# A change to a kernel

A Trainium2 kernel in raw Bass. Each change is traced through the code before it is run; then its result is given, and at the end why.

## The inputs

From the reference program:

~~~python
D_MODEL = 1024
BATCH = 1
SEQ = 512
DEPTH = 1
NSA_HEADS = 8
NSA_KV_GROUPS = 2
NSA_HEAD_DIM = 64
CMP_BLOCK = 32
CMP_STRIDE = 16
CMP_HIDDEN = 128
SEL_BLOCK = 64
SEL_TOPK = 8
WINDOW = 512
Q_BLOCK = 128
GLA_HEADS = 4
GLA_DK = 64
GLA_DV = 128
GLA_CHUNK = 64
GLA_LOWRANK = 16
GLA_TAU = 16.0
D_FF = 2816
EPS = 1e-6
NEG_INF = -1e30
FORCE = 1e9
NSA_Q_W = NSA_HEADS * NSA_HEAD_DIM
NSA_KV_W = NSA_KV_GROUPS * NSA_HEAD_DIM
GLA_K_W = GLA_HEADS * GLA_DK
GLA_V_W = GLA_HEADS * GLA_DV
D_MIX = NSA_Q_W + GLA_V_W
IN_SPLITS = (NSA_Q_W, NSA_KV_W, NSA_KV_W, NSA_KV_W, NSA_KV_W, NSA_KV_W, NSA_KV_W, NSA_HEADS * 3, GLA_K_W, GLA_K_W, GLA_V_W, GLA_V_W, GLA_LOWRANK)
D_IN_PROJ = sum(IN_SPLITS)
D_POOL = D_MODEL
POOL_GROUPS = 4
POOL_GROUP_DIM = D_POOL // POOL_GROUPS
POOL_WINDOWS = (2, 4, 8, 16)
D_MLSTM = D_MODEL
MLSTM_HEADS = 4
HEAD_DIM = D_MLSTM // MLSTM_HEADS
N_DIRS = 2
CONV_WIDTH = 5
CHUNK = 128
N_BRANCHES = 2
NEG_INIT = -1e30
_drawn_inputs = setup_inputs
def setup_inputs(seed=0):
    out = dict(first_inputs(seed))
    for name, value in second_inputs(seed + 1).items():
        if name != "x":
            out[name + "_2"] = value
    return out
def setup_inputs(seed=0):
    import zlib
    import numpy as np
    out = dict(_drawn_inputs(seed))
    spreads = {}
    factors = {'ffn1_norm': 3.915,
     'nsa_pe_k': 64.0,
     'nsa_pe_v': 32.961,
     'gla_norm': 21.793,
     'ffn2_norm': 5.996,
     'conv_qk_b_2': 8.0,
     'b_igate_2': 51.494,
     'nsa_w1_k': 5.354,
     'nsa_w2_k': 5.082}
    for name, (base, spread) in spreads.items():
        noise = np.random.default_rng([zlib.crc32(name.encode()), seed]).standard_normal(out[name].shape)
        drawn = base * np.exp(spread * noise) if base else spread * noise
        out[name] = __import__('jax').numpy.asarray(drawn.astype(out[name].dtype))
    for name, factor in factors.items():
        out[name] = (out[name] * factor).astype(out[name].dtype)
    return out
~~~

## The kernel

This version passes the check below. Parts that the changes do not touch are left out, as marked.

~~~python
from contextlib import ExitStack
import concourse.bass as bass
import numpy as np
from concourse import mybir
F32 = mybir.dt.float32
F32R = mybir.dt.float32r
I32 = mybir.dt.int32
ALU = mybir.AluOpType
ACT = mybir.ActivationFunctionType
AX = mybir.AxisListType
P = 128
T = 512
D = 1024
DC = D // P
TT = T // P
# ... lines 16 to 19 left out
NH, NG, DH = 8, 2, 64
HPG = NH // NG
CMP_BLOCK, CMP_STRIDE, CMP_HID = 32, 16, 128
NCMP = (T - CMP_BLOCK) // CMP_STRIDE + 1
NC32 = NCMP + 1
GH, GDK, GDV, GC = 4, 64, 128, 64
# ... lines 26 to 28 left out
VW = MD + 1
# ... lines 30 to 32 left out
MT_KC, MT_VC, MT_GATE, MT_GK, MT_GQ, MT_Q, MT_VS, MT_VW, MT_KS, MT_KW, MT_GR, MT_GV = (
    0, 1, 2, 3, 5, 7, 11, 12, 13, 14, 15, 19)
MTILES = 23
def kept(t):
    return t if t < MT_Q else t - HPG
RING = 3
POOL_ADDS = 4
PV_BANK = 4
# ... lines 41 to 47 stand in the diff
U_PROJ = U_FFN1 + FFN_UNITS
U_MIXOUT = U_PROJ + MTILES
U_FFN2 = U_MIXOUT + DC
V_UNITS = DC // 2
# ... lines 52 to 82 left out
        self.engine, self.sem, self.n, self.offset = engine, sem, 0, 0
# ... lines 84 to 88 left out
        self.offset, self.per, self.first = i * per, per, self.n
# ... lines 90 to 92 left out
def build(nc, dram, out):
    with ExitStack() as ctx:
        def sb(name, shape, dt=F32, scope=ctx):
            return scope.enter_context(nc.sbuf_tensor(name, shape, dt))
        def sem(name):
            return ctx.enter_context(nc.semaphore(name))
        ps = ctx.enter_context(nc.psum_tensor("ps", [P, 8, T], F32))
# ... lines 100 to 121 left out
        ident, ones = c_("ident"), c_("ones")
# ... lines 123 to 131 left out
        mixer = ExitStack()
        own = ExitStack()
        queries = sb("queries", [P, HPG, T], F32, own)
        own.close()
        o_hi = sb("o_hi", [P, HPG, T], F32R, mixer)
        own = ExitStack()
        cbias = sb("cbias", [P, TT * NH * NC32], F32, own)
        own.close()
        o_lo = sb("o_lo", [P, HPG, T], F32R, mixer)
        own = ExitStack()
        w1 = sb("w1", [P, 2, CMP_BLOCK // 2, CMP_HID], F32, own)
        own.close()
        pc_t = sb("pc_t", [P, NH, T], F32, mixer)
        third_t = pc_t[:, 4:4 + NG, :]
        gel_four, pc_t = pc_t[:, NG, 0:NG * HPG * NC32].rearrange("p (g n) -> p g n", g=NG), pc_t[:, 0:NG, :]
        own = ExitStack()
        gtmp = sb("gtmp", [P, 8, T], F32, own)
        own.close()
# ... lines 150 to 155 stand in the diff
        gel = sb("gel", [P, 2, NG * NC32], F32, mixer)
        kc_t = sb("kc_t", [P, NC32], F32, mixer)
# ... lines 158 to 165 stand in the diff
        state = sb("state", [P, 2, 2, GDV], F32, mixer)
        mixer.close()
        second = ExitStack()
        n_hi = sb("n_hi", [P, DC, T], F32R, second)
# ... lines 170 to 206 left out
        prob = scr[:, 0:2 * RING, :]
        def turned(m, g):
            return third_t[:, g, :] if m % 3 == 2 else prob_t[:, 2 * (m % 3) + g, :]
        def tile_(t):
            return proj[:, kept(t), :]
# ... lines 212 to 236 left out
        score_ready, neg_done, exp_done = sem("score_ready"), sem("neg_done"), sem("exp_done")
        prob_done, turn_ready, prob_t_done = sem("prob_done"), sem("turn_ready"), sem("prob_t_done")
        pv_done, oc_done = sem("pv_done"), sem("oc_done")
        o_hi_done, o_lo_done = sem("o_hi_done"), sem("o_lo_done")
# ... lines 241 to 243 left out
        kst_copied, gv_copied = sem("kst_copied"), sem("gv_copied")
        a_ready, a_done, a_used, i_used = sem("a_ready"), sem("a_done"), sem("a_used"), sem("i_used")
        add_ready, state_done = sem("add_ready"), sem("state_done")
        gsq_done, grms_done = sem("gsq_done"), sem("grms_done")
        grstd_done, o_copied, go_scaled = sem("grstd_done"), sem("o_copied"), sem("go_scaled")
        rl_done = sem("rl_done")
# ... lines 250 to 268 left out
        down_done = sem("down_done")
        silu_done = sem("silu_done")
        hid_done, hid_hi_done, hid_lo_done = sem("hid_done"), sem("hid_hi_done"), sem("hid_lo_done")
        x_done = sem("x_done")
# ... lines 273 to 281 stand in the diff
        row_args, row_exp = sem("row_args"), sem("row_exp")
        edge_done, edge_exp = sem("edge_done"), sem("edge_exp")
        tokrow_ready, tokrow_done = sem("tokrow_ready"), sem("tokrow_done")
        ev_done = sem("ev_done")
# ... lines 286 to 366 left out
        def _(pool):
# ... lines 368 to 382 left out
            for tt in range(TT):
                own = o_tok[:, tt, :].rearrange("p (h d) -> p h d", h=GH)
                pool.wait_ge(o_copied, tt + 1)
# ... lines 386 to 392 left out
            for n in range(POOL_ADDS):
                pool.wait_ge(sum_done, n + 1)
                nc.gpsimd.tensor_tensor(sum_piece(n), sum_piece(n), x_piece(n), ALU.add).then_inc(x_out_pool, 1)
        @block.tensor
        def _(pe):
# ... lines 398 to 448 left out
            def spread_columns(bank, columns):
                for q in range(TT):
                    mm = nc.tensor.matmul(ps[:, bank, q * P:(q + 1) * P], columns[:, q:q + 1].to_broadcast([P, P]),
                                          ident, start=True, stop=True)
# ... lines 453 to 575 left out
            def compressed_heads():
                pe.wait_ge(gate_done, 1)
                pe.wait_ge(gel_done, 2 + NG)
# ... lines 579 to 592 left out
            def compressed_scores():
                pe.wait_ge(proj_done, 2 + MT_Q + HPG)
# ... lines 595 to 604 left out
            def turn_values():
                for b, t in enumerate((MT_VS, MT_VW)):
                    pe.wait_ge(proj_done, 2 + t + 1)
                    for tt in range(TT):
                        at = slice(tt * P, (tt + 1) * P)
                        mm = nc.tensor.transpose(ps[:, 4 + b, at], tile_(t)[:, at], ident)
                    mm.then_inc(tok_ready, 1)
            def turn_compressed():
                pe.wait_ge(cprob_done, 1)
                pe.wait_ge(tok_done, 2)
                for g in range(NG):
                    for qt in range(TT):
                        four = c_score[:, qt, g * HPG:(g + 1) * HPG, :].rearrange("p h n -> p (h n)")
                        mm = nc.tensor.transpose(ps[:, 4 + g, qt * P:(qt + 1) * P], four, ident)
                    mm.then_inc(cmp_pe, 1)
            def turn_linear_values(h):
                pe.wait_ge(proj_done, 2 + MT_GV + h + 1)
                for tt in range(TT):
# ... lines 623 to 662 stand in the diff
                                                  pc_t[r, g, :], start=False, stop=True, skip_group_check=True)
# ... lines 664 to 670 stand in the diff
                        mm = nc.tensor.matmul(ps[:, HALF_BANK + half, m * P:(m + 1) * P], k_in[r, m, tok], q_in[r, m, tok],
# ... lines 672 to 679 stand in the diff
                        at = n % 2 * 2 * GDV + m * GDV
                        mm = nc.tensor.matmul(ps[r, ADD_BANK, at:at + GDV],
                                              kst_tok[ck, tt, m * P + half * GDK:m * P + (half + 1) * GDK],
                                              gv_tok[ck, tt, h * GDV:(h + 1) * GDV], start=True, stop=True,
                                              skip_group_check=True)
                    mm.then_inc(add_ready, 1)
                def linear_intra(tt):
                    pe.wait_ge(a_done, tt + 1)
                    for h, m, half in HEADS_OF:
                        at = O_AT + m * P
                        mm = nc.tensor.matmul(ps[:, HALF_BANK + half, at:at + P], intra[:, half, m, :],
                                              gv_tok[:, tt, h * GDV:(h + 1) * GDV], start=(m == 0), stop=False, skip_group_check=True)
                    mm.then_inc(i_used, 1)
                def linear_inter(n):
                    if n:
                        pe.wait_ge(state_done, n)
                        for h, m, half in HEADS_OF:
                            r = slice(half * GDK, (half + 1) * GDK)
                            ck, at = slice(n % 2 * GC, (n % 2 + 1) * GC), O_AT + m * P
                            mm = nc.tensor.matmul(ps[ck, HALF_BANK + half, at:at + P], q_in[r, m, n * GC:(n + 1) * GC],
                                                  state[r, m, n % 2, :], start=False, stop=False,
                                                  skip_group_check=True)
                        mm.then_inc(a_used, 1)
                def linear_turn(tt):
                    pe.wait_ge(go_scaled, tt + 1)
                    if tt == TT - 1:
                        pe.wait_ge(go_done, 1)
                    for h, m, half in HEADS_OF:
# ... lines 708 to 749 stand in the diff
                def __getitem__(self, at):
                    return (self.first if at[1] < HPG else self.second)[at]
            def to_stream(u0, n, hi, lo, ready):
                def two(i, chunks=None):
                    for j in range(2):
                        pe.wait_ge(x_done, DC * n + 2 * i + j - 1)
                        tile_unit(unit(u0 + j, 2, i), 2 + j, hi, lo, chunks if j == 0 else None, first=HPG)
# ... lines 757 to 798 left out
            def mlstm(h, units=True, core=True):
# ... lines 800 to 834 left out
                def step(n):
# ... lines 836 to 967 left out
        def _(act):
            def head(un):
                u, turn, slot = un
                act.wait_ge(raw_full[slot], 16 * (turn + 1))
                act.wait_ge(unit_done, u - 1)
                nc.scalar.activation(w_hi[:, slot, :], w_raw[:, slot, :], ACT.Copy).then_inc(w_hi_done, 1)
# ... lines 974 to 984 left out
            def raw_head(n, c, gain):
# ... lines 986 to 989 left out
                nc.scalar.activation(h_hi[:, c, :], x[:, c, :], ACT.Copy, scale=weight(gain, c)).then_inc(raw_hi_done, 1)
            def root(n):
                act.wait_ge(ssq_done, n + 1)
                nc.scalar.activation(r_col[:, :], ps[:, 0, 0:TT], ACT.Sqrt, scale=1.0 / D, bias=c_("eps")).then_inc(rms_done, 1)
            def root_row(n):
                act.wait_ge(spread_done, n + 1)
                nc.scalar.activation(r_row[:, :], ps[:, 6 if n == 3 else 1, :], ACT.Copy).then_inc(r_row_done, 1)
            def root_of_both():
                act.wait_ge(ssq_done, 4)
                nc.scalar.activation(x_col[:, :], ps[:, 5, 0:TT], ACT.Sqrt, scale=1.0 / D, bias=c_("eps")).then_inc(rms_done, 1)
                act.wait_ge(mean_done, 1)
                nc.scalar.activation(r_col[:, :], g_col[:, 0:TT], ACT.Sqrt, scale=1.0 / D, bias=c_("eps")).then_inc(rms_done, 1)
            def stream_head(c):
                act.wait_ge(hn_done, c + 1)
                nc.scalar.activation(n_hi[:, c, :], ps[:, STREAM_BANKS[c % 2], :], ACT.Copy).then_inc(hn_hi_done, 1)
            def ffn(u0, n, norm_of, gain):
                def pair(i, first=False):
                    for f in range(2):
# ... lines 1008 to 1019 left out
                        nc.scalar.activation(hid_hi[:, bass.ds(2 * i + f, 1), :].rearrange("p a t -> p (a t)"),
                                             hid[:, f, :], ACT.Copy).then_inc(hid_hi_done, 1)
# ... lines 1022 to 1044 left out
            def project():
# ... lines 1046 to 1056 left out
                def linear_gate(u):
                    act.wait_ge(proj_done, 2 + u + 1)
                    nc.scalar.activation(tile_(u), tile_(u), ACT.Silu).then_inc(gr_done, 1)
                for u in range(MTILES):
# ... lines 1061 to 1073 left out
                    elif u == 9:
# ... lines 1075 to 1079 left out
                        for g in range(NG):
                            own = gel[:, 1, g * NCMP:g * NCMP + NC32].unsqueeze(1).to_broadcast([P, HPG, NC32])
                            nc.scalar.activation(gel_four[:, g, :].rearrange("p (j n) -> p j n", j=HPG), own, ACT.Copy
                                                 ).then_inc(gel_done, 1)
                    elif u == 14:
                        act.wait_ge(cexp_ready, 1)
                        flat = c_score.rearrange("p q h n -> p (q h n)")
                        nc.scalar.activation(flat, flat, ACT.Exp).then_inc(cexp_done, 1)
                    elif u == 18:
                        act.wait_ge(cmp_pe, 6)
                        nc.scalar.activation(pc_t[:, 1, :], ps[:, 5, :], ACT.Copy).then_inc(pct_done[1], 1)
# ... lines 1091 to 1097 left out
            def linear_values(h):
                act.wait_ge(gv_turned, h + 1)
                nc.scalar.activation(gv_tok[:, :, h * GDV:(h + 1) * GDV],
                                     ps[:, GV_BANKS[h], :].rearrange("p (q d) -> p q d", q=TT), ACT.Copy
                                     ).then_inc(gv_copied, 1)
            def duplicate():
                act.wait_ge(proj_done, 2 + 2)
                for s in range(2):
                    for g in range(NG):
                        for half in range(2):
                            act.dma_start(dup[half * DH:(half + 1) * DH, 2 * s + g, :],
                                          tile_(MT_KC + s)[g * DH:(g + 1) * DH]).then_inc(dup_in, 16)
            def decay_arguments():
                for m in range(2):
                    act.wait_ge(z_ready, m + 1)
                    nc.scalar.activation(gtmp[:, 4 * m, :], ps[:, 6 + m, :], ACT.Identity, bias=p_("b_a", m, m + 1))
                    link(nc.scalar.activation(gtmp[:, 4 * m + 1, :], ps[:, 6 + m, :], ACT.Abs, bias=p_("b_a", m, m + 1)))
            def logarithms():
                for m in range(2):
                    link(nc.scalar.activation(gtmp[:, 4 * m + 2, :], gtmp[:, 4 * m + 1, :], ACT.Exp, scale=-1.0))
                for m in range(2):
                    nc.scalar.activation(gtmp[:, 4 * m + 1, :], gtmp[:, 4 * m + 2, :], ACT.Ln, bias=c_("one")
                                         ).then_inc(gln_done, 1)
            def decays(m):
                b = gtmp[:, 4 * m + 3, :]
                act.wait_ge(b_done, m + 1)
                nc.scalar.activation(decay[:, m, :], b, ACT.Exp, scale=1.0 / 16).then_inc(eb_done, 1)
                nc.scalar.activation(gtmp[:, 4 * m + 1, :], b, ACT.Exp, scale=-1.0 / 16).then_inc(eb_done, 1)
# ... lines 1126 to 1147 stand in the diff
                def linear_squares(tt):
                    act.wait_ge(a_used, 2 * tt + 1)
                    for h, m, half in HEADS_OF:
                        k, at = 2 * half + m, O_AT + m * P
                        nc.scalar.activation(square_junk[:, k * P:(k + 1) * P], ps[:, HALF_BANK + half, at:at + P], ACT.Square,
                                             accum_out=g_col[:, tt * GH + k:tt * GH + k + 1]).then_inc(gsq_done, 1)
                def linear_root():
                    act.wait_ge(gsq_done, GH * TT)
                    nc.scalar.activation(g_col[:, :], g_col[:, :], ACT.Sqrt, scale=1.0 / GDV, bias=c_("eps")
                                         ).then_inc(grms_done, 1)
# ... lines 1158 to 1178 stand in the diff
                head_of(HPG - 1)
            def to_stream(u0, n, gain):
                for c in range(DC - 1):
                    head(unit(u0 + c + 2))
                    if c < HPG:
# ... lines 1184 to 1186 left out
                for c in range(HPG, DC):
# ... lines 1188 to 1190 left out
            def take_values(half):
                act.wait_ge(unit_done, U_VALUES[half] + V_UNITS)
                for tt in range(TT):
                    nc.scalar.activation(values_out_of(tt, half), ps[:, tt, :].rearrange("p (h d) -> p h d", h=2), ACT.Copy,
                                         scale=r_col[:, tt:tt + 1]).then_inc(values_out, 1)
# ... lines 1196 to 1218 left out
            def scale_x(c):
                nc.scalar.activation(x[:, c, :], x[:, c, :], ACT.Copy, scale=p_("g_final", c, c + 1)).then_inc(xg_done, 1)
            def gate_logarithms():
# ... lines 1222 to 1226 left out
                nc.scalar.activation(rows_of[1], rows_of[2], ACT.Ln, bias=c_("one")).then_inc(row_l, 1)
            def row_exponentials():
                act.wait_ge(edge_done, 1)
                nc.scalar.activation(edge[:, 4, :], edge[:, 4, :], ACT.Exp).then_inc(edge_exp, 1)
# ... lines 1231 to 1235 left out
                nc.scalar.activation(row_i[0:64, :], raw_i, ACT.Copy).then_inc(row_exp, 1)
            def mlstm(h, units=True, core=True):
# ... lines 1238 to 1251 left out
                def centre(j):
# ... lines 1253 to 1256 left out
                    nc.scalar.activation(scr[:, 2 + j % 2, :], ps[:, head_bank(j, core), :], ACT.Copy,
                                         scale=p_("conv_w")[:, bass.ds(at, 1)])
# ... lines 1259 to 1271 left out
                def decays(d):
                    act.wait_ge(dlog_done, 2 * p + d + 1)
                    nc.scalar.activation(d_mat[:, d, :], d_mat[:, d, :], ACT.Exp).then_inc(dexp_done, 1)
# ... lines 1275 to 1284 left out
                def y_head():
                    for e in range(2):
                        act.wait_ge(y_done, Y_FREE + 2 * p + e + 1)
                        nc.scalar.activation(y_hi[:, bass.ds(2 * p + e, 1), :].rearrange("p a t -> p (a t)"),
                                             yb[:, e, :], ACT.Copy).then_inc(y_hi_done, 1)
                before = {1: [lambda: decays(0), lambda: decays(1)], 6: [squared, root], HEAD_UNITS: [y_head]}
                for j in range(HEAD_UNITS + 1):
# ... lines 1292 to 1300 left out
                    for i in () if units else GATE_B_AT_ACT[j]:
# ... lines 1302 to 1305 left out
                        nc.scalar.activation(merged[:, i, :], ps[:, i % 2, :], ACT.Sigmoid,
                                             bias=p_("b_merge", DC + i, DC + i + 1)).then_inc(ev_done, 1)
# ... lines 1308 to 1311 left out
            def merge_a():
                with act.Fori(0, DC // 2) as i:
                    for j in range(2):
# ... lines 1315 to 1317 left out
                        nc.scalar.activation(gate[:, j, :], ps[:, 4 + 2 * j, :], ACT.Sigmoid,
                                             bias=p_("b_merge")[:, bass.ds(2 * i + j, 1)]).then_inc(mg_sig, 1)
# ... lines 1320 to 1322 left out
                        nc.scalar.activation(m_hi[:, at, :], merged[:, at, :], ACT.Copy).then_inc(m_hi_done, 1)
            def pooled():
                act.wait_ge(mg_done, DC + 2)
                act.dma_start(inv_count[:, :, :].rearrange("p w t -> p (w t)"), dram["inv_count"]).then_inc(inv_in, 16)
                def pool_head(c):
                    act.wait_ge(pool_done, c + 1)
                    nc.scalar.activation(y_hi[:, c, :], scr[:, c, :], ACT.Copy).then_inc(y_hi_done, 1)
                for j in range(DC):
# ... lines 1331 to 1336 left out
                    nc.scalar.activation(u_pad[:, j % 2, 8:8 + T], ps[:, 2 + j % 2, :], ACT.Copy).then_inc(ev_done, 1)
# ... lines 1338 to 1351 left out
                for n in range(2):
                    head(unit(U_MIX2 + n + 2))
                    for c in range(4 * n, 4 * n + 4):
                        act.wait_ge(y_done, Y_FREE + 2 * MH + c + 1)
                        nc.scalar.activation(y_hi[:, c, :], scr[:, c, :], ACT.Copy).then_inc(y_hi_done, 1)
            def output():
# ... lines 1358 to 1360 left out
                for tt in range(TT - 1):
                    act.wait_ge(out_done, tt + 1)
                    nc.scalar.activation(merged[:, 2 * (tt % 2):2 * (tt % 2) + 2, :], ps[:, 2 * tt:2 * tt + 2, :], ACT.Square,
                                         accum_out=g_col[:, tt:tt + 1]).then_inc(osq_done, 1)
# ... lines 1365 to 1367 left out
                for half in range(2):
                    act.wait_ge(out_done, TT + half)
                    nc.scalar.activation(merged[:, 2 + half, :], ps[:, 2 * TT - 2 + half, :], ACT.Square,
                                         accum_out=g_col[:, TT - 1 + half:TT + half]).then_inc(osq_done, 1)
                    act.wait_ge(osq_done, TT + half)
                    if half == 0:
                        nc.scalar.activation(g_col[:, TT - 1:TT], g_col[:, TT - 1:TT], ACT.Identity, scale=1.0 / D,
                                             bias=c_("eps")).then_inc(half_done, 1)
# ... lines 1376 to 1383 left out
            def first_head(u):
                act.wait_ge(raw_full[u], 16)
                nc.scalar.activation(w_hi[:, u, :], w_raw[:, u, :], ACT.Copy).then_inc(w_hi_done, 1)
# ... lines 1387 to 1413 left out
        def _(dve):
# ... lines 1415 to 1431 left out
            def inverse(n):
                dve.wait_ge(rms_done, n + 1)
                nc.vector.reciprocal(r_col[:, :], r_col[:, :]).then_inc(rstd_done, 1)
# ... lines 1435 to 1443 left out
            def ffn(u0, n, norm_of, gain):
# ... lines 1445 to 1464 left out
                for half in range(2):
                    for d in range(4 * half, 4 * half + 4):
# ... lines 1467 to 1470 left out
                        nc.vector.scalar_tensor_tensor(x[:, d, :], ps[:, d, :], 0.5, x[:, d, :],
                                                       ALU.mult, ALU.add).then_inc(x_done, 1)
# ... lines 1473 to 1488 left out
            def beside_projections():
# ... lines 1490 to 1508 left out
                for m in range(2):
# ... lines 1510 to 1512 left out
                    nc.vector.tensor_tensor_scan(s[3], c_("keep"), s[2], 0.0, ALU.mult, ALU.add).then_inc(b_done, 1)
# ... lines 1514 to 1563 left out
                chain.link(nc.vector.reciprocal(c_max[:, :], c_sum[:, :]))
                g0 = gate_tok[:, :, :].rearrange("p q (h b) -> p (q h) b", b=3)[:, :, 0]
# ... lines 1566 to 1571 left out
                nc.vector.tensor_copy(pc_t[:, 0, :], ps[:, 4, :]).then_inc(pct_done[0], 1)
                take(19, 21)
                biases(0)
                negative(0)
# ... lines 1576 to 1610 stand in the diff
                                            ALU.subtract).then_inc(o_lo_done, 1)
                def linear_mask(tt):
                    dve.wait_ge(a_ready, tt + 1)
                    if tt:
                        dve.wait_ge(i_used, tt)
                    nc.vector.copy_predicated(intra[:, :, :, :],
# ... lines 1617 to 1623 stand in the diff
                        dve.wait_ge(a_used, n - 1)
                    for m in range(2):
                        at = n % 2 * 2 * GDV + m * GDV
                        new, add = state[:, m, (n + 1) % 2, :], ps[:, ADD_BANK, at:at + GDV]
                        if n == 0:
                            ins = nc.vector.tensor_copy(new, add)
                        else:
                            end = n * GC + GC - 1
                            ins = nc.vector.scalar_tensor_tensor(new, state[:, m, n % 2, :], decay[:, m, end:end + 1], add,
                                                                 ALU.mult, ALU.add)
                    ins.then_inc(state_done, 1)
                def linear_copy(tt):
                    dve.wait_ge(gsq_done, GH * (tt + 1))
                    nc.vector.tensor_copy(o_tok[:, tt, :].rearrange("p (e d) -> p e d", e=2),
                                          ps[:, HALF_BANK:HALF_BANK + 2, O_AT:T]).then_inc(o_copied, 1)
                def linear_out(tt):
                    dve.wait_ge(go_turned, tt + 1)
                    dve.wait_ge(gr_done, GH)
# ... lines 1642 to 1677 stand in the diff
                    dve.wait_ge(unit_done, u0 + c + 1)
                    nc.vector.tensor_tensor(x[:, c, :], ps[:, 2 + c % 2, :], x[:, c, :], ALU.add).then_inc(x_done, 1)
                    if c < HPG:
                        raw_tail(n, c, gain)
                    if 1 <= c < DC - 1:
                        add_square(n, c)
                for c in range(HPG, DC):
# ... lines 1685 to 1762 left out
            def mlstm(h, units=True, core=True):
# ... lines 1764 to 1815 left out
                def step(n):
                    s, d = STEPS[n]
                    c = chunk_of(s, d)
                    if s < NCH - 1:
# ... lines 1820 to 1823 left out
                        for e in range(2):
                            new, add = c_state[:, d, e, :], ps[:, add_bank(n) + e, 0:VW]
# ... lines 1826 to 1842 left out
                def roots():
                    dve.wait_ge(hrms_done, p + 1)
                    nc.vector.reciprocal(r_col[:, :], r_col[:, :]).then_inc(hrstd_done, 1)
# ... lines 1846 to 1893 left out
            def merge_a():
                with dve.Fori(0, DC // 2) as i:
                    chain.enter(i, 2)
                    for j in range(2):
# ... lines 1898 to 1902 left out
                        nc.vector.tensor_tensor(m, m, gate[:, j, :], ALU.add).then_inc(mg_done, 1)
# ... lines 1904 to 1907 left out
            def pooled():
# ... lines 1909 to 1911 left out
                def tail(c, first):
                    dve.wait_ge(y_hi_done, first + c + 1)
                    nc.vector.tensor_tensor(y_lo[:, c, :], scr[:, c, :], y_hi[:, c, :].bitcast(F32), ALU.subtract
                                            ).then_inc(y_lo_done, 1)
                for c in range(DC):
# ... lines 1917 to 1920 left out
                    src, span, turn = u, 1, 0
                    while span < w:
# ... lines 1923 to 1925 left out
                        src, span, turn = dst, 2 * span, 1 - turn
# ... lines 1927 to 1959 left out
            dve.sem_inc(o_lo_done, 1)
# ... lines 1961 to 1991 left out
        at, width = CONSTS[name]
# ... lines 1993 to 2066 left out
        at, width = PARAMS[name]
# ... lines 2068 to 2105 left out
~~~

## The check

Each version is built for the chip and then run in the instruction-level simulator with its race detector on. The run must end, and the outputs must be finite and agree with the reference within bounds. A version can fail by a data race, a semaphore race, a deadlock, NaN or inf, wrong values, a read of memory that it has not written, or a refusal by the build. The simulator fills memory that was never written with NaN and refuses most reads of bytes that still belong to an earlier tile.

## Change 1, to the kernel above

~~~diff
--- before.py
+++ after.py
@@ -41,7 +41,8 @@
 HALF_BANK, ADD_BANK = 5, 7
 O_AT = 2 * P
 GO_BANKS = (6, 7, 5, 6)
-LIN_SLOTS = 6
+LIN_SLOTS = 3
+GO_SLOT = 15
 GV_BANKS = (5, 7, 6, 4)
 FFN_UNITS = 2 * FT + FT
 U_FFN1 = 0
@@ -150,6 +151,7 @@
         prob_t = sb("prob_t", [P, 4, T], F32, mixer)
         bias = sb("bias", [P, NG, T], F32, mixer)
         beyond = sb("beyond", [P, 2, T], F32, mixer)
+        nmax, psum_l = beyond[:, 0, 0:4 * RING], beyond[:, 1, 0:4 * RING]
         proj = sb("proj", [P, MTILES - HPG, T], F32, mixer)
         v_tok = sb("v_tok", [P, TT, 2, NG * DH], F32, mixer)
         gate_tok = sb("gate_tok", [P, TT, 3 * NH], F32, mixer)
@@ -158,8 +160,6 @@
         vc_tok = sb("vc_tok", [P, NG, DH], F32, mixer)
         c_max = sb("c_max", [P, TT * NH], F32, mixer)
         c_sum = sb("c_sum", [P, TT * NH], F32, mixer)
-        nmax = sb("nmax", [P, 2 * RING], F32, mixer)
-        psum_l = sb("psum_l", [P, 2 * RING], F32, mixer)
         decay = sb("decay", [P, 2, T], F32, mixer)
         gv_tok = sb("gv_tok", [P, TT, GH * GDV], F32, mixer)
         intra = sb("intra", [P, 2, 2, P], F32, mixer)
@@ -273,9 +273,21 @@
         dve_chain = sem("dve_chain")
         act_chain = sem("act_chain")
         out_sem = sem("out_sem")
-        PAIRS = [(j, b, qt) for j in range(HPG) for b in range(2) for qt in range(TT)]
-        NPAIR = len(PAIRS)
-        PER_J = NPAIR // HPG
+        BATCH_PARTS = [((0, 3),), ((0, 0), (0, 2)), ((0, 1), (1, 1)), ((1, 0), (1, 2)), ((1, 3),)]
+        PER_J = len(BATCH_PARTS)
+        NBATCH = HPG * PER_J
+        def parts_of(n):
+            at, found = 0, []
+            for i, (b, qt) in enumerate(BATCH_PARTS[n % PER_J]):
+                w = (qt + 1) * P
+                found.append((i, b, qt, at, w))
+                at += w
+            assert at == T
+            return n // PER_J, found
+        def parts_before(n):
+            return sum(len(BATCH_PARTS[k % PER_J]) for k in range(n))
+        def column(n, i, g):
+            return 4 * (n % RING) + 2 * i + g
         HEADS_OF = [(h, h // 2, h % 2) for h in range(GH)]
         x_out, x_out_pool = sem("x_out"), sem("x_out_pool")
         rows_in, row_l = sem("rows_in"), sem("row_l")
@@ -623,40 +635,41 @@
                     at = slice(tt * P, (tt + 1) * P)
                     mm = nc.tensor.transpose(ps[:, GV_BANKS[h], at], tile_(MT_GV + h)[:, at], ident)
                 mm.then_inc(gv_turned, 1)
-            def scores(m):
-                j, b, qt = PAIRS[m]
-                w = (qt + 1) * P
-                for g in range(NG):
-                    r = slice(g * DH, (g + 1) * DH)
-                    if m >= 1:
-                        pe.wait_ge(neg_done, 2 * m - 1 + g)
-                    nc.tensor.matmul(ps[:, g, 0:w], queries[r, j, qt * P:(qt + 1) * P],
-                                     tile_((MT_KS, MT_KW)[b])[r, 0:w], start=True, stop=True
-                                     ).then_inc(score_ready, 1)
+            def scores(n):
+                j, parts = parts_of(n)
+                for i, b, qt, at, w in parts:
+                    for g in range(NG):
+                        r = slice(g * DH, (g + 1) * DH)
+                        if n >= 1 and i == 0:
+                            pe.wait_ge(neg_done, 2 * parts_before(n) - 1 + g)
+                        nc.tensor.matmul(ps[:, g, at:at + w], queries[r, j, qt * P:(qt + 1) * P],
+                                         tile_((MT_KS, MT_KW)[b])[r, 0:w], start=True, stop=True
+                                         ).then_inc(score_ready, 1)
             def attention():
-                def turn(m):
-                    j, b, qt = PAIRS[m]
+                def turn(n):
                     for g in range(NG):
-                        pe.wait_ge(prob_done, 2 * m + g + 1)
-                        if m >= 1:
-                            pe.wait_ge(prob_t_done, 2 * m - 1 + g)
+                        pe.wait_ge(prob_done, 2 * parts_before(n + 1) - 1 + g)
+                        if n >= 1:
+                            pe.wait_ge(prob_t_done, 2 * n - 1 + g)
+                        for kt in range(TT):
+                            at = slice(kt * P, (kt + 1) * P)
+                            mm = nc.tensor.transpose(ps[:, 2 + g, at], prob[:, 2 * (n % RING) + g, at], ident)
+                        mm.then_inc(turn_ready, 1)
+                def values(n):
+                    j, parts = parts_of(n)
+                    if n % PER_J == 0:
+                        pe.wait_ge(o_lo_done, j + 1)
+                    pe.wait_ge(prob_t_done, 2 * n + 2)
+                    for i, b, qt, first, w in parts:
                         for kt in range(qt + 1):
-                            at = slice(kt * P, (kt + 1) * P)
-                            mm = nc.tensor.transpose(ps[:, 2 + g, at], prob[:, 2 * (m % RING) + g, at], ident)
-                        mm.then_inc(turn_ready, 1)
-                def values(m):
-                    j, b, qt = PAIRS[m]
-                    if m % PER_J == 0:
-                        pe.wait_ge(o_lo_done, j + 1)
-                    pe.wait_ge(prob_t_done, 2 * m + 2)
-                    for kt in range(qt + 1):
-                        for g in range(NG):
-                            mm = nc.tensor.matmul(ps[g * DH:(g + 1) * DH, PV_BANK, qt * P:(qt + 1) * P],
-                                                  v_tok[:, kt, b, g * DH:(g + 1) * DH],
-                                                  turned(m, g)[:, kt * P:(kt + 1) * P],
-                                                  start=(m % PER_J == 0), stop=False, skip_group_check=True)
+                            at = slice(first + kt * P, first + (kt + 1) * P)
+                            for g in range(NG):
+                                mm = nc.tensor.matmul(ps[g * DH:(g + 1) * DH, PV_BANK, qt * P:(qt + 1) * P],
+                                                      v_tok[:, kt, b, g * DH:(g + 1) * DH], turned(n, g)[:, at],
+                                                      start=(n % PER_J == 0 and kt == 0), stop=False,
+                                                      skip_group_check=True)
                     mm.then_inc(pv_done, 1)
-                    if m % PER_J == PER_J - 1:
+                    if n % PER_J == PER_J - 1:
                         r = slice(j * NC32, (j + 1) * NC32)
                         for g in range(NG):
                             mm = nc.tensor.matmul(ps[g * DH:(g + 1) * DH, PV_BANK, :], vc_tok[r, g, :],
@@ -664,7 +677,9 @@
                         mm.then_inc(oc_done, 1)
                 def linear_scores(tt):
                     tok = slice(tt * P, (tt + 1) * P)
-                    if tt:
+                    if tt == 0:
+                        pe.wait_ge(gv_copied, GH)
+                    else:
                         pe.wait_ge(o_copied, tt)
                     for h, m, half in HEADS_OF:
                         r = slice(half * GDK, (half + 1) * GDK)
@@ -672,8 +687,6 @@
                                               start=True, stop=True)
                     mm.then_inc(a_ready, 1)
                 def state_addition(n):
-                    if n:
-                        pe.wait_ge(state_done, n)
                     tt, ck = n // 2, slice(n % 2 * GC, (n % 2 + 1) * GC)
                     for h, m, half in HEADS_OF:
                         r = slice(half * GDK, (half + 1) * GDK)
@@ -708,42 +721,42 @@
                         at = (2 * half + m) * GDV
                         mm = nc.tensor.transpose(ps[:, GO_BANKS[tt], h * P:(h + 1) * P], o_tok[:, tt, at:at + GDV], ident)
                     mm.then_inc(go_turned, 1)
-                def linear(m):
-                    tt, step = m // LIN_SLOTS, m % LIN_SLOTS
-                    if tt < TT:
-                        if step == 0 and tt:
-                            state_addition(2 * tt)
-                        elif step == 1:
-                            if tt == 0:
-                                pe.wait_ge(gv_copied, GH)
-                                state_addition(0)
-                            linear_scores(tt)
-                        elif step == 2:
-                            linear_intra(tt)
-                            linear_inter(2 * tt)
-                        elif step == 3:
-                            linear_inter(2 * tt + 1)
-                            if tt < TT - 1:
-                                state_addition(2 * tt + 1)
-                    elif 26 <= m < 26 + TT:
-                        linear_turn(m - 26)
-                for m in range(NPAIR):
-                    if m + 2 < NPAIR:
-                        scores(m + 2)
-                    if m == 0:
+                def linear_states(tt):
+                    pe.wait_ge(state_done, 2 * tt + 1)
+                    if tt < TT - 1:
+                        state_addition(2 * tt + 1)
+                    linear_inter(2 * tt)
+                    linear_inter(2 * tt + 1)
+                    if tt < TT - 1:
+                        pe.wait_ge(add_ready, 2 * tt + 2)
+                        state_addition(2 * tt + 2)
+                for n in range(NBATCH):
+                    tt, step = (n - 1) // LIN_SLOTS, (n - 1) % LIN_SLOTS
+                    beside = 1 <= n and tt < TT
+                    late = n % PER_J == 2 and n > 2
+                    if n + 2 < NBATCH:
+                        scores(n + 2)
+                    if n == 0:
                         pe.wait_ge(pct_done[0], 1)
                         turn_linear_values(2)
                         turn_linear_values(3)
-                    linear(m)
-                    late = m % PER_J == 2 and m > 2
+                    if beside and step == 0:
+                        linear_scores(tt)
+                    if n >= 2 and not late:
+                        values(n - 2)
+                    if n == 1:
+                        state_addition(0)
+                    elif beside and step == 2:
+                        linear_states(tt)
+                    if beside and step == 1:
+                        linear_intra(tt)
+                    if GO_SLOT <= n < GO_SLOT + TT:
+                        linear_turn(n - GO_SLOT)
+                    turn(n)
                     if late:
-                        turn(m)
-                    if m >= 2:
-                        values(m - 2)
-                    if not late:
-                        turn(m)
-                values(NPAIR - 2)
-                values(NPAIR - 1)
+                        values(n - 2)
+                values(NBATCH - 2)
+                values(NBATCH - 1)
             class Joined:
                 def __init__(self, first, second):
                     self.first, self.second = first, second
@@ -1126,22 +1139,20 @@
                 act.wait_ge(kst_diff, m + 1)
                 nc.scalar.activation(gtmp[:, 4 * m + 2, :], gtmp[:, 4 * m + 2, :], ACT.Exp,
                                      scale=1.0 / 16).then_inc(kst_exp, 1)
-            def exponent(m):
-                w = (PAIRS[m][2] + 1) * P
-                for g in range(NG):
-                    r = 2 * (m % RING) + g
-                    act.wait_ge(neg_done, 2 * m + g + 1)
-                    nc.scalar.activation(prob[:, r, 0:w], prob[:, r, 0:w], ACT.Exp, scale=-1.0,
-                                         bias=nmax[:, r:r + 1], accum_out=psum_l[:, r:r + 1]).then_inc(exp_done, 1)
+            def exponent(n):
+                for i, b, qt, at, w in parts_of(n)[1]:
+                    for g in range(NG):
+                        own, col = prob[:, 2 * (n % RING) + g, at:at + w], column(n, i, g)
+                        act.wait_ge(neg_done, 2 * (parts_before(n) + i) + g + 1)
+                        nc.scalar.activation(own, own, ACT.Exp, scale=-1.0, bias=nmax[:, col:col + 1],
+                                             accum_out=psum_l[:, col:col + 1]).then_inc(exp_done, 1)
             def attention():
-                def copy(m):
-                    w = (PAIRS[m][2] + 1) * P
-                    if m >= 3:
-                        act.wait_ge(pv_done, m - 2)
+                def copy(n):
+                    if n >= 3:
+                        act.wait_ge(pv_done, n - 2)
                     for g in range(NG):
-                        act.wait_ge(turn_ready, 2 * m + g + 1)
-                        nc.scalar.activation(turned(m, g)[:, 0:w], ps[:, 2 + g, 0:w], ACT.Copy
-                                             ).then_inc(prob_t_done, 1)
+                        act.wait_ge(turn_ready, 2 * n + g + 1)
+                        nc.scalar.activation(turned(n, g), ps[:, 2 + g, :], ACT.Copy).then_inc(prob_t_done, 1)
                 def head_of(j):
                     act.wait_ge(oc_done, j + 1)
                     nc.scalar.activation(o_hi[:, j, :], ps[:, PV_BANK, :], ACT.Copy).then_inc(o_hi_done, 1)
@@ -1158,21 +1169,22 @@
                 def linear_head(h):
                     act.wait_ge(go_done, TT)
                     nc.scalar.activation(h_hi[:, 4 + h, :], gated_v[:, h, :], ACT.Copy).then_inc(go_hi, 1)
-                for m in range(NPAIR):
-                    if m == 0:
+                for n in range(NBATCH):
+                    if n == 0:
                         linear_values(2)
                         linear_values(3)
-                    if m + 2 < NPAIR:
-                        exponent(m + 2)
-                    copy(m)
-                    if m % PER_J == 1 and m > 1:
-                        head_of(m // PER_J - 1)
-                    if m % LIN_SLOTS == 4 and m < TT * LIN_SLOTS:
-                        linear_squares(m // LIN_SLOTS)
-                    if m == 23:
+                    if n + 2 < NBATCH:
+                        exponent(n + 2)
+                    if n and n % LIN_SLOTS == 0 and n <= TT * LIN_SLOTS:
+                        linear_squares(n // LIN_SLOTS - 1)
+                    copy(n)
+                    if n % PER_J == 1 and n > 1:
+                        head_of(n // PER_J - 1)
+                    if n == TT * LIN_SLOTS + 1:
                         linear_root()
-                    if m >= 30:
-                        linear_head(m - 30)
+                    if n == NBATCH - 1:
+                        linear_head(0)
+                        linear_head(1)
                 load_root()
                 for h in range(2, GH):
                     linear_head(h)
@@ -1576,35 +1588,37 @@
                 take(21, 22)
             def biases(j):
                 if j:
-                    dve.wait_ge(neg_done, 2 * PER_J * j)
+                    dve.wait_ge(neg_done, 2 * parts_before(PER_J * j))
                 for g in range(NG):
                     h = j + HPG * g
                     ins = nc.vector.tensor_scalar(bias[:, g, :], c_("dist"), c_("slope")[:, h:h + 1], None, ALU.mult)
                 ins.then_inc(bias_done, 1)
                 dve.wait_ge(bias_done, j + 1)
-            def negative(m):
-                j, b, qt = PAIRS[m]
-                w = (qt + 1) * P
-                for g in range(NG):
-                    r = 2 * (m % RING) + g
-                    dve.wait_ge(score_ready, 2 * m + g + 1)
-                    if m >= RING:
-                        dve.wait_ge(turn_ready, 2 * (m - RING) + g + 1)
-                    nc.vector.tensor_tensor_reduce(prob[:, r, 0:w], ps[:, g, 0:w], bias[:, g, T - w:T],
-                                                   -1.0, 3.0e38, ALU.add, ALU.min, nmax[:, r:r + 1]
-                                                   ).then_inc(neg_done, 1)
+            def negative(n):
+                for i, b, qt, at, w in parts_of(n)[1]:
+                    for g in range(NG):
+                        col = column(n, i, g)
+                        if i == 0:
+                            dve.wait_ge(score_ready, 2 * parts_before(n + 1) - 1 + g)
+                        if n >= RING and i == 0:
+                            dve.wait_ge(turn_ready, 2 * (n - RING) + g + 1)
+                        nc.vector.tensor_tensor_reduce(prob[:, 2 * (n % RING) + g, at:at + w], ps[:, g, at:at + w],
+                                                       bias[:, g, T - w:T], -1.0, 3.0e38, ALU.add, ALU.min,
+                                                       nmax[:, col:col + 1]).then_inc(neg_done, 1)
             def attention():
-                def finish(m):
-                    j, b, qt = PAIRS[m]
-                    w, r = (qt + 1) * P, 2 * (m % RING)
-                    dve.wait_ge(exp_done, 2 * m + 2)
-                    nc.vector.reciprocal(psum_l[:, r:r + 2], psum_l[:, r:r + 2]).then_inc(rl_done, 1)
-                    dve.wait_ge(rl_done, m + 1)
-                    for g in range(NG):
-                        h = j + HPG * g
-                        nc.vector.tensor_scalar(prob[:, r + g, 0:w], prob[:, r + g, 0:w], psum_l[:, r + g:r + g + 1],
-                                                gate_tok[:, qt, 3 * h + b + 1:3 * h + b + 2], ALU.mult, ALU.mult
-                                                ).then_inc(prob_done, 1)
+                def finish(n):
+                    j, parts = parts_of(n)
+                    sums = psum_l[:, column(n, 0, 0):column(n, 0, 0) + 2 * len(parts)]
+                    dve.wait_ge(exp_done, 2 * parts_before(n + 1))
+                    nc.vector.reciprocal(sums, sums).then_inc(rl_done, 1)
+                    dve.wait_ge(rl_done, n + 1)
+                    for i, b, qt, at, w in parts:
+                        for g in range(NG):
+                            h, col = j + HPG * g, column(n, i, g)
+                            own = prob[:, 2 * (n % RING) + g, at:at + w]
+                            nc.vector.tensor_scalar(own, own, psum_l[:, col:col + 1],
+                                                    gate_tok[:, qt, 3 * h + b + 1:3 * h + b + 2], ALU.mult, ALU.mult
+                                                    ).then_inc(prob_done, 1)
                 def tail_of(j):
                     dve.wait_ge(o_hi_done, j + 1)
                     nc.vector.tensor_tensor(o_lo[:, j, :], ps[:, PV_BANK, :], o_hi[:, j, :].bitcast(F32),
@@ -1617,7 +1631,7 @@
                                               c_("gmask").bitcast(I32).unsqueeze(1).unsqueeze(1).to_broadcast([P, 2, 2, P]),
                                               ps[:, HALF_BANK:HALF_BANK + 2, 0:O_AT].rearrange("p e (m t) -> p e m t", m=2)).then_inc(a_done, 1)
                 def linear_state(n):
-                    dve.wait_ge(add_ready, n + 1)
+                    dve.wait_ge(add_ready, n + 2 if n % 2 and n < T // GC - 2 else n + 1)
                     if n >= 1:
                         dve.wait_ge(state_done, n)
                     if n >= 2:
@@ -1642,36 +1656,34 @@
                     own = gated_v[:, :, tt * P:(tt + 1) * P]
                     nc.vector.scalar_tensor_tensor(own, ps[:, GO_BANKS[tt], :].rearrange("p (h t) -> p h t", h=GH), p_("g_gla"), own,
                                                    ALU.mult, ALU.mult).then_inc(go_done, 1)
-                def linear(m):
-                    tt, step = m // LIN_SLOTS, m % LIN_SLOTS
-                    if tt < TT:
-                        if step == 0 and tt:
+                def linear(n):
+                    tt, step = (n - 1) // LIN_SLOTS, (n - 1) % LIN_SLOTS
+                    if 1 <= n <= TT * LIN_SLOTS:
+                        if step == 0:
+                            linear_mask(tt)
+                        elif step == 1:
+                            if tt:
+                                linear_state(2 * tt - 1)
                             linear_state(2 * tt)
-                        elif step == 1:
-                            if tt == 0:
-                                linear_state(0)
-                            linear_mask(tt)
-                        elif step == 3 and tt < TT - 1:
-                            linear_state(2 * tt + 1)
-                        elif step == 5:
+                        else:
                             linear_copy(tt)
-                    elif m == 24:
+                    elif n == TT * LIN_SLOTS + 2:
                         dve.wait_ge(grms_done, 1)
                         nc.vector.reciprocal(g_col[:, :], g_col[:, :]).then_inc(grstd_done, 1)
-                    elif 26 <= m < 26 + TT:
-                        linear_out(m - 26)
+                    elif GO_SLOT <= n < GO_SLOT + TT:
+                        linear_out(n - GO_SLOT)
                 negative(1)
-                for m in range(NPAIR):
-                    finish(m)
-                    if m == 0:
+                for n in range(NBATCH):
+                    finish(n)
+                    if n == 0:
                         take(22, 23)
-                    if m % PER_J == 2 and m > 2:
-                        tail_of(m // PER_J - 1)
-                    if m + 2 < NPAIR:
-                        if (m + 2) % PER_J == 0:
-                            biases((m + 2) // PER_J)
-                        negative(m + 2)
-                    linear(m)
+                    if n % PER_J == 2 and n > 2:
+                        tail_of(n // PER_J - 1)
+                    if n + 2 < NBATCH:
+                        if (n + 2) % PER_J == 0:
+                            biases((n + 2) // PER_J)
+                        negative(n + 2)
+                    linear(n)
                 tail_of(HPG - 1)
             def to_stream(u0, n, gain):
                 for c in range(DC):
~~~

### Trace

1. Hunks in order.
   - Constants: `LIN_SLOTS` becomes 3 and `GO_SLOT = 15` is new.
   - `nmax` and `psum_l` become views of `beyond`, and their own tensors go.
   - `PAIRS` becomes 5 batches per head (20 in all), each filling 512 columns, with helpers `parts_of`, `parts_before` and `column`.
   - PE: `scores` (banks 0,1), `turn` (2,3), `values` (bank 4), linear attention (banks 5,6,7) and the loop.
   - ACT: `exponent`, `copy`, squares, root, heads.
   - DVE: `biases`, `negative`, `finish`, `linear_state` wait, linear schedule, loop.

2. Batch geometry. The widths are 512; 128+384; 256+256; 128+384; 512. The assertion `at == T` holds for each. `parts_before` gives 0,1,3,5,7,8 for n=0..5, so each head has 8 parts as before. Every (b, qt) appears once.

3. `scores`/`negative` on banks 0,1. Is a bank overwritten while it is read? For batch 1, PE waits for `neg_done` 1 (g=0) and 2 (g=1). For batch 2 it waits for 5 and 6, where batch 1's increments run 3..6 in the order (i0,g0),(i0,g1),(i1,g0),(i1,g1). At 5 both bank 0 reads are over. DVE waits for `score_ready` 5 for batch 1, g=0: the (i1,g0) product is the fifth, and only bank 1 is still being written. A second `start=True` in one bank clears bits, not data (the Trainium skill, PSUM page), and no score group accumulates. This pairing holds.

4. Slots and columns. `column` spans 0..11, inside `4 * RING`. `negative(n+2)` rewrites the columns of batch n-1, which `exponent(n-1)` read. `finish(n-1)` already waited for `exp_done` at `2 * parts_before(n)`. `exponent(n+2)` rewrites `psum_l` after `neg_done` of n+2, behind `finish(n-1)` on the DVE queue and in completion. `reciprocal` covers 2 or 4 adjacent columns and `rl_done` n+1 follows. `prob` reuse waits for `turn_ready` 2(n-3)+g+1.

5. The moved bytes. `prob_t` 4T, `bias` 2T and `beyond` 2T lie where `gtmp` [8,T] lay, so `nmax` is in `gtmp[:, 6, :]` and `psum_l` in `gtmp[:, 7, :]`. Those held the m=1 exponential for kst and b. ACT reads b in `decays(1)` on its own queue. Is the m=1 kst exponential consumed before `negative(0)`? The product and its transposes are in lines left out. Gate key tiles are 5 and 6, while `negative(0)` stands after `take(19, 21)` and needs scores(0) from PE. `biases(0)` already overwrites `gtmp[4:6]` just before. The printed lines show no late reader, but they do not prove it; this stays the open point. `nmax` and `psum_l` are written by `negative` and `accum_out` before their first reads.

6. `turn`, `copy`, `values`. Turn waits for `prob_done` at 2*parts_before(n+1)-1+g; for batch 1 these are 5 and 6, matching `finish`'s order. Copy waits for `pv_done` n-2, one per batch, which covers `values(n-3)` on slot n%3. `third_t` and `prob_t` rows are T wide, so the full copy fits. Batches 0 and 1 use b=0 only, as the first two pairs did, so the tiles needed early do not change.

7. Accumulation in bank 4. Could the start flag wipe a sum? At n%5==0 only (0,3) runs, and kt=0 starts for g=0 (partitions 0-63) and g=1 (64-127), which are separate quadrants. kt=1..3 add in columns 384-511. Batch 1 meets clear bits in columns 0-127 and 256-383 and overwrites at its kt=0, then adds. Batch 2's first part does the same for 128-255 and its second adds; batches 3 and 4 add. The closing product over all 512 columns finds every bit set. Correct sums result. `values` offsets `first + kt * P` match the transposed blocks.

8. Head turnover. values(5) is late at n=7 and waits for `o_lo_done` 2. ACT `head_of(0)` at n=6 needs `oc_done` 1 from values(4), at PE n=6. DVE `tail_of(0)` comes after `finish(7)` and before `negative(9)`. PE has issued scores(9) and turn(7) by then. No cycle; n=12 and 17 are the same, and the last head closes after the loops.

9. Linear part, first trip.
   - PE n=1: waits for `gv_copied` 4 (ACT supplies it in its n=0), then `linear_scores(0)` and `state_addition(0)`. This wait also frees banks 5, 6, 7 and 4.
   - DVE n=1: mask. PE n=2: intra after `a_done` 1. DVE n=2: `linear_state(0)` needs `add_ready` 1.
   - PE n=3: `state_done` 1, addition(1), inter(1) gives `a_used` 1, waits for `add_ready` 2, addition(2).
   - ACT n=3: squares before copy(3), as PE puts the states before turn(3). DVE n=3: copy gives `o_copied` 1 for PE n=4.

10. Bank 7 collision? Additions 1 and 2 contract rows 64-127 and 0-63, different row tiles in one bank, which the skill's PSUM page calls an error when concurrent. `pe.wait_ge(add_ready, 2 * tt + 2)` separates them; `state_done` separates addition(2tt) from addition(2tt+1). DVE `linear_state(1)` waits for n+2=3, both additions, so PE does not write while DVE reads. For n=3 and 5 it waits for 5 and 7; for n=6 it waits for 7, and seven additions exist.

11. State ping-pong. `linear_state(2tt)` writes slot 1 after `a_used` 2tt-1, the last reader on PE. `linear_state(2tt-1)` writes slot 0 after `a_used` 2tt-2, inter(2tt-2). inter(2tt) reads slot 0 and inter(2tt+1) reads slot 1, both intact under `state_done` 2tt+1, since linear_state(2tt+1) comes only in a later slot and waits for `a_used` 2tt. Middle trip: DVE n=5 runs states 1 and 2; PE n=6 waits for 3. Last: DVE n=11 reaches 7, PE n=12 waits for 7 and yields `a_used` 7; ACT n=12 waits for 7.

12. Tail. `linear_root` at ACT n=13 has `gsq_done` 16. The DVE reciprocal at n=14 follows `linear_copy(3)` at n=12, so the pool's scaling, if gated by it in the lines left out, leaves banks 6, 7, 5 free for `linear_turn` at n=15..18. The turn at 18 reuses bank 6 after `go_done` 1 from DVE n=15. `linear_out` ends at n=18; ACT n=19 takes heads 0 and 1, then 2 and 3. All four heads are made.

13. Operands keep legal engines and fp32; PSUM groups stay in one bank. Space shrinks. No count found wrong. The riskiest new access is `nmax`/`psum_l` in the bytes of `gtmp[:, 6:8, :]`. Against PE and ACT, `score_ready` and `neg_done` order those writes if the kst work precedes scores(0). Its consumer is unseen. The forecast is that the version passes, with residual doubt on that overlay.

Verdict before the run: it passes the check (chance of passing: 82 in 100).

### Result

The version passed the check. It also gave the right result on a Trainium2 chip.

## Why change 1 passed

A near version failed with a data race:

~~~text
PsumBankConflict: PSUM bank conflict (core 0): DVE READ(ps) and the earlier PE WRITE(ps) both use PSUM bank 0, partitions 0-31, and nothing orders them: the earlier instruction is PE instruction #2235 and engine DVE is only synchronized with PE instructions through #2233.
Prior Instruction I-1497 :  PE Matmult out=[dt.float32@ps_set+128:[[4096, 128], [1, 384]]] in=[dt.float32@proj_set+4608:[[9728, 64], [1, 384]], dt.float32@queries_set+256:[[2048, 64], [1, 128]]] start_tensor_calc=True stop_tensor_calc=True tile_size=(64, 128) tile_position=(0, 0)  update:S[score_ready]++1
[cut]
~~~

From that version to this one (the hunks that bear on the fault; 7 others are left out):

~~~diff
--- before.py
+++ after.py
@@ -1600,5 +1599,6 @@
                     for g in range(NG):
                         col = column(n, i, g)
-                        dve.wait_ge(score_ready, 2 * (parts_before(n) + i) + g + 1)
+                        if i == 0:
+                            dve.wait_ge(score_ready, 2 * parts_before(n + 1) - 1 + g)
                         if n >= RING and i == 0:
                             dve.wait_ge(turn_ready, 2 * (n - RING) + g + 1)
~~~

The easiest place to break is banks 0 and 1. A batch such as `((0, 0), (0, 2))` puts two score products into each bank, and PE issues them part by part. For batch 1 the increments are 3 (part 0, g=0), 4 (part 0, g=1), 5 (part 1, g=0) and 6 (part 1, g=1). DVE's read of part 0 must therefore wait for part 1 of the same g. `dve.wait_ge(score_ready, 2 * parts_before(n + 1) - 1 + g)` asks for 5 and 6.

The near version waited for `2 * (parts_before(n) + i) + g + 1`, which is 3 for the first read. Its message names the PE write at `ps_set+128`, 384 columns, with queries at +256 and keys at `proj_set+4608` (slot 9, `MT_KS`). That is head 0, part (0, 2), g=0, the fifth product. DVE was synchronized only through #2233, two before #2235, which fits the third product. The reader is likely the part 0, g=0 `tensor_tensor_reduce` of `negative(1)`; the message does not print it.

The columns are disjoint, but the Trainium skill's PSUM page says two engines collide by bank and 32-partition quadrant, not by address. In the other direction, `neg_done` 5 and 6 hold back PE's scores for batch 2.

The trace in hindsight. The forecast was right. Step 3 decided it: it found that DVE waits for the fifth product before it reads bank 0. Step 5 has one false statement: "Gate key tiles are 5 and 6". The printed tuple gives `MT_GK` = 3 and `MT_GQ` = 5, so the key tiles are 3 and 4, and 5 and 6 are the gate queries. The open doubt there, `nmax` and `psum_l` in the old bytes of `gtmp` rows 6 and 7, rested on left-out lines; the pass under the race detector settles it. Step 12 rested in part on the pool's scaling, also left out. Recounting steps 7, 10 and 11 gives the same starts, `add_ready` values 3, 5, 7 and final `state_done` 7.

To carry over. When several matmuls of a batch are packed into one PSUM bank on the same 32-partition quadrants, with no PE wait for the reader between them, and another engine reads them part by part, check that the first read waits for the last of these writes, counted in the PE's issue order, and that the next batch's first write waits for the last read.
